# A change to a kernel

A Trainium2 kernel in Tile for eight cores. Each change is traced through the code before it is run; then its result is given, and at the end why.

## The inputs

From the reference program:

~~~python
D_MODEL = 2048
BATCH = 1
SEQ = 256
DEPTH = 2
N_EVEN = (DEPTH + 1) // 2
N_ODD = DEPTH // 2
EPS = 1e-6
A_HEADS = 8
A_QK_DIM = 64
A_V_DIM = 2 * A_QK_DIM
A_QK_WIDTH = A_HEADS * 2 * A_QK_DIM
A_WIDTH = A_HEADS * A_V_DIM
ROPE_THETA = 500000.0
ROPE_DIM = A_QK_DIM // 4
Q_BLOCK = 128
B_GROUPS = 8
B_GROUP_DIM = 128
B_WIDTH = B_GROUPS * B_GROUP_DIM
B_CHUNK = 128
EVEN_IN = 2 * A_QK_WIDTH + A_WIDTH + 2 * B_WIDTH
EVEN_OUT = A_WIDTH + B_WIDTH
C_EXPAND = 128
C_HEADS = D_MODEL // C_EXPAND
C_DK = C_EXPAND
C_DV = D_MODEL // C_HEADS
C_WIDTH = C_HEADS * C_DK
C_CHUNK = 64
ODD_IN = 5 * C_WIDTH
FFN_HIDDEN = ((8 * D_MODEL // 3 + 255) // 256) * 256
kernel_name = "hybrid_diffattn_gmlp_hgrn2_encoder"
_first_inputs = setup_float32
_narrow_inputs = setup_float32
~~~

The reference program's inputs, by name, type and shape, before any split over the cores:

~~~text
x: bfloat16 [1, 256, 2048]
mix_norm: bfloat16 [2, 2048]
even_w_in: bfloat16 [1, 2048, 5120]
even_w_out: bfloat16 [1, 2048, 2048]
diff_lq1: bfloat16 [1, 64]
diff_lk1: bfloat16 [1, 64]
diff_lq2: bfloat16 [1, 64]
diff_lk2: bfloat16 [1, 64]
diff_subln: bfloat16 [1, 128]
gmlp_ln_g: bfloat16 [1, 1024]
gmlp_ln_b: bfloat16 [1, 1024]
gmlp_w_s: bfloat16 [1, 8, 128, 128]
gmlp_b_s: bfloat16 [1, 8, 128]
hgrn_w_in: bfloat16 [1, 2048, 10240]
hgrn_w_out: bfloat16 [1, 2048, 2048]
hgrn_lower_bounds: bfloat16 [2, 2, 2048]
hgrn_g_norm: bfloat16 [1, 2048]
ffn_norm: bfloat16 [2, 2048]
ffn_w_gate: bfloat16 [2, 2048, 5632]
ffn_w_up: bfloat16 [2, 2048, 5632]
ffn_w_down: bfloat16 [2, 5632, 2048]
final_norm: bfloat16 [2048]
~~~

## The kernel

This version passes the check below. Parts that the changes do not touch are left out, as marked.

~~~python
import math
import ml_dtypes
import numpy as np
import concourse.bass as bass
from concourse import mybir
ALL = ("core_a", "core_b", "hbm")
GROUPS = [list(range(8))]
EPS = 1e-6
D = 2048
def input_shard_spec():
    return {
        "even_w_out": (None, None, ALL),
        "hgrn_w_out": (None, None, ALL),
        "ffn_w_gate": (None, None, ALL),
        "ffn_w_up": (None, None, ALL),
        "ffn_w_down": (None, ALL, None),
        "ffn_norm": (None, ALL),
        "gmlp_ln_g": (None, ALL),
        "gmlp_ln_b": (None, ALL),
        "gmlp_w_s": (None, ALL, None, None),
        "gmlp_b_s": (None, ALL, None),
        "hgrn_lower_bounds": (None, None, ALL),
# ... lines 23 to 38 left out
def kernel(tc, ins, outs):
    nc = tc.nc
    bf, f32, u32 = mybir.dt.bfloat16, mybir.dt.float32, mybir.dt.uint32
    A = mybir.ActivationFunctionType
    O = mybir.AluOpType
    X = mybir.AxisListType.X
    SYNC = mybir.DependencyInfo(mybir.DependencyClass.Sync, mybir.DependencyReason.DATA)
# ... lines 46 to 54 left out
    ):
        def bank(shape=(128, 512), dt=f32):
            return pp.tile(list(shape), dt, tag="bank", name="bank", bufs=7)
        def tbank():
            return bank((128, 1024), bf)
        def b4(name, shape, dt):
            return sp.tile(list(shape), dt, name=name, tag="b4", bufs=5)
        def c2(name, shape, dt):
            return sp.tile(list(shape), dt, name=name, tag="c2", bufs=8)
        def c1(name, shape, dt):
            return sp.tile(list(shape), dt, name=name, tag="c1", bufs=12)
        def ra(name, shape):
            return wp.tile(list(shape), bf, name=name, tag="ra", bufs=10)
        def rb(name):
            return wp.tile([128, 16, 256], bf, name=name, tag="rb", bufs=4)
        stream = []
        NP = 16
        FREE = 6
        DEPTH = 5
        after = []
        def wload(dst, src):
            dma = nc.sync.dma_start(out=dst, in_=src)
            if after:
                tc.add_manual_dep(dma.ins, after.pop().ins.name, SYNC, reason="after")
            if len(stream) >= FREE:
                tc.add_manual_dep(dma.ins, stream[-DEPTH].ins.name, SYNC, reason="pace")
            stream.append(dma)
        def wload_k(dst, src, step):
            for k in range(0, dst.shape[1], step):
                wload(dst[:, k:k + step, :], src[:, k:k + step, :])
# ... lines 85 to 88 left out
        mk = sp.tile([128, 4, 128], bf, name="mk")
        nc.scalar.dma_start(out=mk[:, 0, :], in_=masks_d[:, 0:128])
        pra = sp.tile([16, 128], bf, name="pra")
        nc.scalar.dma_start(out=pra[:], in_=ins["mix_norm"][0, :].rearrange("(a b) -> a b", b=128))
        def w0_sec(dst, s, k0, nk):
            wload(dst, ins["even_w_in"][0, k0 * 128:(k0 + nk) * 128, s * 1024:(s + 1) * 1024].rearrange("(k p) c -> p k c", p=128)[:, :, bass.ds(pid * 128, 128)])
# ... lines 95 to 109 left out
        rope = sp.tile([128, 2, 2, 16], f32, name="rope")
        nc.scalar.dma_start(out=rope[:].rearrange("p a b c -> p (a b c)"), in_=rope_d[:, :])
        prow = sp.tile([NP, 128], bf, name="prow")
        nc.gpsimd.dma_start(out=prow[4:5, :], in_=ins["gmlp_b_s"][0, :, :])
        nc.gpsimd.dma_start(out=prow[5:6, :], in_=ins["diff_subln"][0:1, :])
        ws = sp.tile([128, 128], bf, name="ws")
        nc.gpsimd.dma_start(out=ws[:], in_=ins["gmlp_w_s"][0, 0, :, :])
        prow1 = sp.tile([1, 512], bf, name="prow1")
        nc.gpsimd.dma_start(out=prow1[:, 0:128], in_=ins["gmlp_ln_g"][0:1, :])
        nc.gpsimd.dma_start(out=prow1[:, 128:256], in_=ins["gmlp_ln_b"][0:1, :])
        for n, key in enumerate(("diff_lq1", "diff_lq2", "diff_lk1", "diff_lk2")):
            nc.gpsimd.dma_start(out=prow1[:, 256 + n * 64:320 + n * 64], in_=ins[key][0:1, :])
        nc.gpsimd.dma_start(out=prow[0:4, :], in_=ins["ffn_norm"][:, :].rearrange("l (a b) -> (l a) b", b=128))
        nc.gpsimd.dma_start(out=prow[6:8, :], in_=ins["hgrn_g_norm"][0, :].rearrange("(a b) -> a b", b=128))
        nc.gpsimd.dma_start(out=prow[8:16, :], in_=ins["hgrn_lower_bounds"][:, :, :].rearrange("d l (a b) -> (d l a) b", b=128))
        prm = sp.tile([2, 128], bf, name="prm")
        nc.sync.dma_start(out=prm[:], in_=ins["mix_norm"][1, :].rearrange("(r a b) -> r a b", a=2, b=128)[bass.ds(pid, 1), :, :].rearrange("r a b -> (r a) b"))
        nc.sync.dma_start(out=mk[:, 1:4, :].rearrange("p a b -> p (a b)"), in_=masks_d[:, 128:512])
        xres = sp.tile([128, 2, 256], bf, name="xres")
        nc.sync.dma_start(out=xres[:], in_=ins["x"][0, :, :].rearrange("(t p) d -> p t d", p=128)[:, :, bass.ds(pid * 256, 256)])
        def load_cols(name, key, l=0):
            w = rb(name)
            wload_k(w[:], ins[key][l, :, :].rearrange("(k p) c -> p k c", p=128), 4)
            return w
        def load_sec(s):
            w = rb("w1")
            wload_k(w[:], ins["hgrn_w_in"][0, :, s * 2048:(s + 1) * 2048].rearrange("(k p) c -> p k c", p=128)[:, :, bass.ds(pid * 256, 256)], 4)
            return w
        def load_gu(l, key, g):
            c = ra("wgu", [128, 4, 704])
            wload_k(c[:], ins[key][l, g * 512:(g + 1) * 512, :].rearrange("(k p) c -> p k c", p=128), 1)
            return c
        def load_d(l, n):
            c = ra("wd", [128, 6, 512])
            cs = slice(n * 512, (n + 1) * 512)
            wload_k(c[:, 0:4, :], ins["ffn_w_down"][l, 0:512, cs].rearrange("(k p) c -> p k c", p=128), 2)
            wload(c[0:96, 4:6, :], ins["ffn_w_down"][l, 512:704, cs].rearrange("(k p) c -> p k c", p=96))
            return c
        ET = mybir.EngineType
# ... lines 149 to 151 left out
        wbank = pp.tile([128, 512], f32, tag="warm", name="warm", bufs=1)
        onesb = sp.tile([1, 128], bf, name="onesb")
        nc.gpsimd.memset(onesb[:], 1.0)
        def warm(n):
            for _ in range(n):
                nc.tensor.matmul(wbank[:, :], ident, mk[:].rearrange("p a b -> p (a b)"), start=True, stop=True)
        mhalf = sp.tile([128, 4], f32, name="mhalf")
        nc.gpsimd.memset(mhalf[:], -0.5)
        onesf = sp.tile([128, 128], f32, name="onesf")
        nc.gpsimd.memset(onesf[:], 1.0)
        LV = [128, 64, 32, 16]
        def rstd_of(ss, scale, n=1):
            v = sp.tile([128, n], f32, name="rv", tag=f"rv{n}", bufs=4)
            nc.vector.tensor_scalar(out=v[:], in0=ss, scalar1=scale, scalar2=EPS, op0=O.mult, op1=O.add)
            r = sp.tile([128, n], f32, name="rs", tag=f"rs{n}", bufs=6)
            nc.gpsimd.tensor_tensor(out=r[:], in0=v[:], in1=mhalf[:, 0:n], op=O.pow)
            return r
        junk = sp.tile([128, 256], bf, name="junk")
        jbig = b4("jbig", [128, 2048], bf)
        ssx = sp.tile([128, 2], f32, name="ssx")
# ... lines 172 to 174 left out
        gmx = sp.tile([128, 16], f32, name="gmx")
        nc.vector.tensor_copy(out=gmx[:], in_=pps[:, 0:16])
        xT = [b4(f"xT{q}", [128, 8, 256], bf) for q in range(2)]
        for t in range(2):
            nc.scalar.activation(out=jbig[:], in_=x_sb[t][:], func=A.Square, accum_out=ssx[:, t:t + 1])
        def x_turn(t, q):
            tp = tbank()
            for i in range(8):
                k = q * 8 + i
                nc.tensor.transpose(tp[:, i * 128:(i + 1) * 128], x_sb[t][:, k * 128:(k + 1) * 128], ident)
            nc.vector.tensor_tensor(
                out=xT[q][:, :, t * 128:(t + 1) * 128],
                in0=tp[:].rearrange("p (a b) -> p a b", b=128),
                in1=gmx[:, q * 8:(q + 1) * 8].unsqueeze(2).to_broadcast([128, 8, 128]), op=O.mult)
# ... lines 189 to 193 left out
        def xs(k, t):
            return xT[k // 8][:, k % 8, t * 128:(t + 1) * 128]
        def even_proj(bs, rhs, n, ks=range(16)):
            for k in ks:
                for t in range(2):
                    nc.tensor.matmul(bs[t][:, 0:n], xs(k, t), rhs(k), start=(k == 0), stop=(k == 15))
        rxh = sp.tile([128, 2], f32, name="rxh")
        nc.vector.tensor_scalar_mul(out=rxh[:], in0=rx[:], scalar1=0.5)
        G1, G2 = 4 * 0.044715, 2 * 0.7978845608028654
        def gelu_a(name, bs):
            zh = c1("zh" + name, [128, 2, 128], f32)
            sq = c1("sq" + name, [128, 2, 128], f32)
            for t in range(2):
                nc.scalar.mul(out=zh[:, t, :], in_=bs[t][:, 0:128], mul=rxh[:, t:t + 1])
            nc.scalar.activation(out=sq[:], in_=zh[:], func=A.Square)
            return zh, sq
        def gelu_b(zh, sq):
            nc.vector.tensor_scalar(out=sq[:], in0=sq[:], scalar1=G1, scalar2=1.0, op0=O.mult, op1=O.add)
            nc.vector.tensor_tensor(out=sq[:], in0=sq[:], in1=zh[:], op=O.mult)
        def gelu_c(zh, sq):
            nc.scalar.activation(out=sq[:], in_=sq[:], func=A.Tanh, scale=G2)
        def gelu_d(dst, zh, sq):
            f2 = lambda a: a.rearrange("p t c -> p (t c)")
            nc.vector.scalar_tensor_tensor(out=f2(dst[:]), in0=f2(sq[:]), scalar=1.0, in1=f2(zh[:]), op0=O.add, op1=O.mult)
        def two(a):
            return a.rearrange("p t c -> p (t c)")
# ... lines 220 to 226 left out
        stat = sp.tile([128, 4], f32, name="stat")
        nc.vector.tensor_reduce(out=stat[:, 0:2], in_=vbg[:], axis=X, op=O.add)
        for t in range(2):
            nc.scalar.activation(out=junk[:, 0:128], in_=vbg[:, t, :], func=A.Square, accum_out=stat[:, 2 + t:3 + t])
        gstat = sp.tile([128, 8, 4], f32, name="gstat")
        with tc.collective(replica_groups=GROUPS, shared_outs=[gstat[:]], sems=1) as cc:
            inc = cc.remote_dma_broadcast_einops(gstat[:], stat[:], remote_sem=cc.sems[0], repeat="R p f -> S p R f")
            cc.wait_inc(cc.sems[0], inc, acquire=[gstat[:]])
        QT, KT = {}, {}
        for B in LV:
            QT[B] = sp.tile([128, 4, 128], bf, name=f"QT{B}")
            KT[B] = sp.tile([128, 4, 128], bf, name=f"KT{B}")
            nc.gpsimd.memset(QT[B][:], 0.0)
            nc.gpsimd.memset(KT[B][:], 0.0)
        pqk = [bank(), bank()]
        wqk = lambda k: w_qk[k // 8][:, k % 8, :, :].rearrange("p s c -> p (s c)")
        even_proj(pqk, wqk, 256, range(8))
        par = sp.tile([128, 18], f32, name="par")
# ... lines 245 to 251 left out
        wst = sp.tile([128, 128], bf, name="wst")
# ... lines 253 to 255 left out
        subln8 = sp.tile([128, 1], f32, name="subln8")
        nc.vector.tensor_scalar_mul(out=subln8[:], in0=par[:, 5:6], scalar1=0.8)
        lam = sp.tile([128, 1], f32, name="lam")
        lpr = sp.tile([128, 128], f32, name="lpr")
        nc.vector.tensor_tensor(out=lpr[:], in0=bpar[:, 256:384], in1=bpar[:, 384:512], op=O.mult)
        lsum = sp.tile([128, 2], f32, name="lsum")
        nc.vector.tensor_reduce(out=lsum[:], in_=lpr[:].rearrange("p (a b) -> p a b", a=2), axis=X, op=O.add)
        lexp = sp.tile([128, 2], f32, name="lexp")
        nc.scalar.activation(out=lexp[:], in_=lsum[:], func=A.Exp)
        lam_init = 0.8 - 0.6 * math.exp(-0.3 * 0)
        nc.vector.tensor_scalar(out=lam[:], in0=lexp[:, 0:1], scalar1=lexp[:, 1:2], scalar2=lam_init, op0=O.subtract, op1=O.add)
# ... lines 267 to 271 left out
        ra_ = sp.tile([128, 8, 16], f32, name="ra_")
        rb_ = sp.tile([128, 8, 16], f32, name="rb_")
        v4 = lambda a: a.rearrange("p (t g) d -> p t g d", t=2)
        rp = lambda n, a, b: rope[:, n, :, a:b].unsqueeze(2).to_broadcast([128, 2, 4, b - a])
        nc.vector.tensor_tensor(out=v4(ra_[:]), in0=v4(qk16[:, :, 0:16]), in1=rp(0, 0, 16), op=O.mult)
        nc.vector.tensor_tensor(out=v4(rb_[:, :, 0:8]), in0=v4(qk16[:, :, 8:16]), in1=rp(1, 0, 8), op=O.mult)
        nc.vector.tensor_tensor(out=v4(rb_[:, :, 8:16]), in0=v4(qk16[:, :, 0:8]), in1=rp(1, 8, 16), op=O.mult)
        nc.vector.tensor_tensor(out=qk16[:, :, 0:16], in0=ra_[:], in1=rb_[:], op=O.add)
        pv = [bank(), bank()]
        even_proj(pv, lambda k: w_v[:, k, :], 128, range(8))
        tq = tbank()
        for n in range(2):
            for t in range(2):
                nc.tensor.transpose(tq[:, n * 256 + t * 128:n * 256 + (t + 1) * 128], qk[:, t, n * 128:(n + 1) * 128], ident)
        qkT = c1("qkT", [128, 2, 256], bf)
        nc.vector.tensor_copy(out=qkT[:].rearrange("p a b -> p (a b)"), in_=tq[:, 0:512])
        gs = sp.tile([128, 4], f32, name="gs")
        nc.vector.tensor_reduce(out=gs[:], in_=gstat[:].rearrange("p r f -> p f r"), axis=X, op=O.add)
        mu = sp.tile([128, 4], f32, name="mu")
        nc.vector.tensor_scalar_mul(out=mu[:], in0=gs[:], scalar1=1.0 / 1024)
        var = sp.tile([128, 2], f32, name="var")
        nc.vector.tensor_tensor(out=var[:], in0=mu[:, 0:2], in1=mu[:, 0:2], op=O.mult)
        nc.vector.tensor_tensor(out=var[:], in0=mu[:, 2:4], in1=var[:], op=O.subtract)
        rv = rstd_of(var[:], 1.0, 2)
        sc = [[bank(), bank()] for _ in range(2)]
        mx = sp.tile([128, 4], f32, name="mx")
        nmx = sp.tile([128, 4], f32, name="nmx")
        pr = c2("pr", [128, 4, 256], bf)
        sm = sp.tile([128, 4], f32, name="sm")
        for t in range(2):
            for c in range(2):
                nc.tensor.matmul(sc[t][c][:, 0:256], qkT[c * 64:(c + 1) * 64, 0, t * 128:(t + 1) * 128], qkT[c * 64:(c + 1) * 64, 1, :], start=True, stop=True)
        even_proj(pv, lambda k: w_v[:, k, :], 128, range(8, 16))
        for n in range(4):
            nc.vector.tensor_reduce(out=mx[:, n:n + 1], in_=sc[n // 2][n % 2][:, 0:256], axis=X, op=O.max)
            nc.vector.tensor_scalar_mul(out=nmx[:, n:n + 1], in0=mx[:, n:n + 1], scalar1=-0.125)
        for n in range(4):
            nc.scalar.activation(out=pr[:, n, :], in_=sc[n // 2][n % 2][:, 0:256], func=A.Exp, scale=0.125, bias=nmx[:, n:n + 1], accum_out=sm[:, n:n + 1])
        v = c1("v", [128, 2, 128], bf)
        for t in range(2):
            nc.scalar.mul(out=v[:, t, :], in_=pv[t][:, 0:128], mul=rx[:, t:t + 1])
        ri = sp.tile([128, 4], f32, name="ri")
        rl = sp.tile([128, 2], f32, name="rl")
        att = c1("att", [128, 2, 256], bf)
        oa = sp.tile([128, 2, 128], bf, name="oa")
        sso = sp.tile([128, 2], f32, name="sso")
        aT = c1("aT", [128, 2, 2, 128], bf)
        def diff(t):
            nc.vector.reciprocal(out=ri[:, 2 * t:2 * t + 2], in_=sm[:, 2 * t:2 * t + 2])
            nc.vector.tensor_scalar(out=rl[:, t:t + 1], in0=ri[:, 2 * t + 1:2 * t + 2], scalar1=lam[:], scalar2=None, op0=O.mult)
            p1 = c1("p1", [128, 256], f32)
            nc.vector.tensor_scalar(out=p1[:], in0=pr[:, 2 * t + 1, :], scalar1=rl[:, t:t + 1], scalar2=None, op0=O.mult)
            nc.vector.scalar_tensor_tensor(out=att[:, t, :], in0=pr[:, 2 * t, :], scalar=ri[:, 2 * t:2 * t + 1], in1=p1[:], op0=O.mult, op1=O.subtract)
        def diff_turn(t):
            ta = tbank()
            for j in range(2):
                nc.tensor.transpose(ta[:, j * 128:(j + 1) * 128], att[:, t, j * 128:(j + 1) * 128], ident)
            nc.scalar.copy(out=aT[:, t].rearrange("p a b -> p (a b)"), in_=ta[:, 0:256])
        def diff_av(t):
            op = bank()
            for j in range(2):
                nc.tensor.matmul(op[:, 0:128], aT[:, t, j, :], v[:, j, :], start=(j == 0), stop=(j == 1))
            nc.scalar.activation(out=junk[:, 128:256], in_=op[:, 0:128], func=A.Square, accum_out=sso[:, t:t + 1])
            return op
        diff(0)
        vbn = c1("vbn", [128, 2, 128], bf)
        tmp = c1("vtmp", [128, 2, 128], f32)
        for t in range(2):
            nc.vector.tensor_scalar(out=tmp[:, t, :], in0=vbg[:, t, :], scalar1=mu[:, t:t + 1], scalar2=rv[:, t:t + 1], op0=O.subtract, op1=O.mult)
        row = lambda a, b: bpar[:, a:b].unsqueeze(1).to_broadcast([128, 2, 128])
        nc.gpsimd.tensor_tensor(out=tmp[:], in0=tmp[:], in1=row(0, 128), op=O.mult)
        nc.gpsimd.tensor_tensor(out=vbn[:], in0=tmp[:], in1=row(128, 256), op=O.add)
        diff(1)
        pu = [bank(), bank()]
        even_proj(pu, lambda k: w_u[:, k, :], 128, range(8))
        diff_turn(0)
        even_proj(pu, lambda k: w_u[:, k, :], 128, range(8, 16))
        zu, su_ = gelu_a("u", pu)
        op0 = diff_av(0)
        diff_turn(1)
        gelu_b(zu, su_)
        gelu_c(zu, su_)
        op1 = diff_av(1)
        svp = bank()
        nc.tensor.matmul(svp[:, 0:256], wst[:], two(vbn[:]), start=True, stop=True)
        ro0 = rstd_of(sso[:, 0:1], 1.0 / 128)
        u = c1("u", [128, 2, 128], f32)
        gelu_d(u, zu, su_)
        nc.vector.tensor_scalar(out=oa[:, 0, :], in0=op0[:, 0:128], scalar1=ro0[:], scalar2=None, op0=O.mult)
        ro1 = rstd_of(sso[:, 1:2], 1.0 / 128)
        def allgather(dst, src, t):
            with tc.collective(replica_groups=GROUPS, shared_outs=[dst[:]], sems=1, stream=("ag", t)) as cc:
                inc = cc.remote_dma_broadcast_einops(dst[:].bitcast(u32), src[:].bitcast(u32), remote_sem=cc.sems[0], repeat="R p f -> S p R f")
                cc.wait_inc(cc.sems[0], inc, acquire=[dst[:]])
        def gtile(t):
            return sp.tile([128, 8, 258], bf, name="gat", tag=f"gat{t}", bufs=2)
        def ptile(t):
            return sp.tile([128, 258], bf, name="pay", tag=f"pay{t}", bufs=2)
        def stat_col(pay):
            return pay[:, 256:258].bitcast(f32)
        def gstat_rstd(g):
            s = sp.tile([128, 1], f32, name="gss", tag="gss", bufs=4)
            nc.vector.tensor_reduce(out=s[:], in_=g[:, :, 256:258].bitcast(f32).rearrange("p r o -> p o r"), axis=X, op=O.add)
            return rstd_of(s[:], 1.0 / D)
        h = sp.tile([128, 2, 256], f32, name="h")
        identf = sp.tile([128, 128], f32, name="identf")
        nc.gpsimd.tensor_copy(out=identf[:], in_=ident)
        def new_h(t, acc, res, scale=None):
            hb, pay = c1("hb", [128, 256], bf), ptile(t)
            jk = c1("jk", [128, 256], bf)
            if res is None:
                nc.scalar.copy(out=hb[:], in_=acc[:, 0:256])
                nc.vector.tensor_copy(out=h[:, t, :], in_=acc[:, 0:256])
                nc.scalar.activation(out=jk[:], in_=acc[:, 0:256], func=A.Square, accum_out=stat_col(pay))
                return hb, pay
            sc_ = 1.0 if scale is None else scale[:]
            nc.vector.scalar_tensor_tensor(out=hb[:], in0=acc[:, 0:256], scalar=sc_, in1=res, op0=O.mult, op1=O.add)
            nc.vector.scalar_tensor_tensor(out=h[:, t, :], in0=acc[:, 0:256], scalar=sc_, in1=res, op0=O.mult, op1=O.add)
            nc.scalar.activation(out=jk[:], in_=h[:, t, :], func=A.Square, accum_out=stat_col(pay))
            return hb, pay
        def send_h(t, hp, gcol):
            hb, pay = hp
            g = gtile(t)
            tp = tbank()
            for j in range(2):
                nc.tensor.transpose(tp[:, j * 128:(j + 1) * 128], hb[:, j * 128:(j + 1) * 128], ident)
            for j in range(2):
                nc.vector.tensor_scalar(out=pay[:, j * 128:(j + 1) * 128], in0=tp[:, j * 128:(j + 1) * 128], scalar1=par[:, gcol + j:gcol + j + 1], scalar2=None, op0=O.mult)
            allgather(g, pay, t)
            return g
        ob = sp.tile([128, 2, 128], bf, name="ob")
        nc.vector.scalar_tensor_tensor(out=two(ob[:]), in0=svp[:, 0:256], scalar=par[:, 4:5], in1=two(u[:]), op0=O.add, op1=O.mult)
        nc.vector.tensor_scalar(out=oa[:, 1, :], in0=op1[:, 0:128], scalar1=ro1[:], scalar2=None, op0=O.mult)
        mg = []
        for t in range(2):
            pay, g = ptile(t), gtile(t)
            tp = tbank()
            nc.tensor.transpose(tp[:, 0:128], oa[:, t, :], ident)
            nc.tensor.transpose(tp[:, 128:256], ob[:, t, :], ident)
            nc.vector.tensor_scalar(out=pay[:, 0:128], in0=tp[:, 0:128], scalar1=subln8[:], scalar2=None, op0=O.mult)
            nc.scalar.copy(out=pay[:, 128:256], in_=tp[:, 128:256])
            nc.gpsimd.memset(stat_col(pay), 0.0)
            allgather(g, pay, t)
            mg.append(g)
        wo0 = load_cols("wo0", "even_w_out")
        wg0 = [load_gu(0, "ffn_w_gate", g) for g in range(4)]
        wu0 = [load_gu(0, "ffn_w_up", g) for g in range(4)]
        wd0 = [load_d(0, n) for n in range(2)]
        pps = tbank()
        nc.tensor.transpose(pps[:, 0:2], prm[:, :], ident[0:2, 0:2])
        nc.vector.tensor_copy(out=par[:, 16:18], in_=pps[:, 0:2])
        pl = par[:, 8:16].rearrange("p (d l h) -> p d l h", d=2, l=2)
        ldiff = sp.tile([128, 2, 2], f32, name="ldiff")
        nc.vector.tensor_tensor(out=ldiff[:], in0=pl[:, :, 1, :], in1=pl[:, :, 0, :], op=O.subtract)
        lbt = sp.tile([128, 4], f32, name="lbt")
        nc.scalar.activation(out=lbt[:], in_=ldiff[:].rearrange("p d h -> p (d h)"), func=A.Tanh, scale=0.5)
        fs = sp.tile([128, 4], f32, name="fs")
        fb = sp.tile([128, 4], f32, name="fb")
        nc.vector.tensor_scalar(out=fs[:], in0=lbt[:], scalar1=-0.25, scalar2=0.25, op0=O.mult, op1=O.add)
        lb = sp.tile([128, 4], f32, name="lb")
        fs2 = sp.tile([128, 4], f32, name="fs2")
        nc.vector.tensor_scalar(out=lb[:], in0=lbt[:], scalar1=0.5, scalar2=0.5, op0=O.mult, op1=O.add)
        nc.vector.tensor_scalar(out=fs2[:], in0=lbt[:], scalar1=-0.5, scalar2=0.5, op0=O.mult, op1=O.add)
        nc.vector.tensor_scalar(out=fb[:], in0=lbt[:], scalar1=0.25, scalar2=0.75, op0=O.mult, op1=O.add)
        nc.scalar.preload_act_table_set("silu_and_others")
        def out_proj(hp, g, w, evn, ks, res=None):
            if res is not None:
                nc.tensor.matmul(hp[:, 0:256], ident, res, start=True, stop=False)
            for k in ks:
                r, j = k // 2, k % 2
                nc.tensor.matmul(hp[:, 0:256], g[:, r, j * 128:(j + 1) * 128], w[:, j * 8 + r if evn else k, :], start=(k == 0 and not evn), stop=(k == 15))
        def out_projs(mg, w, res, gcol):
            hp = [bank(), bank()]
            out_proj(hp[0], mg[0], w, True, range(16), res[:, 0, :])
            hb0 = new_h(0, hp[0], None)
            out_proj(hp[1], mg[1], w, True, range(6), res[:, 1, :])
            g0 = send_h(0, hb0, gcol)
            out_proj(hp[1], mg[1], w, True, range(6, 16))
            hb1 = new_h(1, hp[1], None)
            warm(2)
            g1 = send_h(1, hb1, gcol)
            return [g0, g1]
        warm(6)
        hg = out_projs(mg, wo0, xres, 0)
        warm(4)
        class Ffn:
            def __init__(self, hg):
                self.hg, self.sg, self.rs, self.hT = hg, [None, None], [None, None], [None, None]
            def proj(self, t, w, n, b, ks=range(16)):
                for k in ks:
                    i = nc.tensor.matmul(b[:, 0:352], self.hg[t][:, k // 2, (k % 2) * 128:(k % 2 + 1) * 128], w[k // 4][:, k % 4, n * 352:(n + 1) * 352], start=(k == 0), stop=(k == 15))
                return i
            def gate(self, t, w, hooks={}):
                self.rs[t] = gstat_rstd(self.hg[t])
                bs = [bank(), bank()]
                self.sg[t] = sp.tile([128, 704], bf, name="sg", tag="sg", bufs=2)
                for k in range(16):
                    for n in range(2):
                        self.last = self.proj(t, w, n, bs[n], [k])
                    if k in hooks:
                        hooks[k]()
                for n in range(2):
                    nc.scalar.activation(out=self.sg[t][:, n * 352:(n + 1) * 352], in_=bs[n][:, 0:352], func=A.Silu, scale=self.rs[t][:])
            def up(self, t, w, hooks={}):
                self.hid = sp.tile([128, 704], bf, name="hid", tag="hid", bufs=2)
                for n in range(2):
                    b = bank()
                    for k in range(16):
                        self.proj(t, w, n, b, [k])
                        if n == 0 and k in hooks:
                            hooks[k]()
                    nc.vector.scalar_tensor_tensor(out=self.hid[:, n * 352:(n + 1) * 352], in0=b[:, 0:352], scalar=self.rs[t][:], in1=self.sg[t][:, n * 352:(n + 1) * 352], op0=O.mult, op1=O.mult)
            def turn_a(self, t):
                self.tp = tbank()
                for k in range(2):
                    nc.tensor.transpose(self.tp[:, k * 128:(k + 1) * 128], self.hid[:, k * 128:(k + 1) * 128], ident)
                self.hT[t] = sp.tile([128, 768], bf, name="hT", tag="hT", bufs=2)
                nc.scalar.copy(out=self.hT[t][:, 0:256], in_=self.tp[:, 0:256])
            def turn_b(self, t):
                tp = tbank()
                for k in range(2, 4):
                    nc.tensor.transpose(tp[:, k * 128 - 256:k * 128 - 128], self.hid[:, k * 128:(k + 1) * 128], ident)
                for k in range(2):
                    nc.tensor.transpose(tp[0:96, 256 + k * 128:384 + k * 128], self.hid[:, 512 + k * 96:608 + k * 96], ident)
                nc.vector.tensor_copy(out=self.hT[t][:, 256:512], in_=tp[:, 0:256])
                nc.scalar.copy(out=self.hT[t][0:96, 512:768], in_=tp[0:96, 256:512])
            def turn(self, t):
                self.turn_a(t)
                self.turn_b(t)
            def down(self, t, wd, ns):
                if 0 in ns:
                    self.snd, self.rcv = b4("snd", [128, 8, 256], bf), b4("rcv", [128, 8, 256], bf)
                snd, rcv = self.snd, self.rcv
                for n in ns:
                    b = bank()
                    for k in range(6):
                        kp = 128 if k < 4 else 96
                        nc.tensor.matmul(b[:, :], self.hT[t][0:kp, k * 128:(k + 1) * 128], wd[n][0:kp, k, :], start=(k == 0), stop=(k == 5))
                    dst = snd[:, 2 * n:2 * n + 2, :].rearrange("p a b -> p (a b)")
                    if n % 2:
                        nc.vector.tensor_copy(out=dst, in_=b[:, :])
                    else:
                        nc.scalar.copy(out=dst, in_=b[:, :])
                if 3 in ns:
                    with tc.collective(replica_groups=GROUPS, shared_outs=[rcv[:]], sems=1, stream=("aa", t)) as cc:
                        inc = cc.remote_dma_broadcast_einops(rcv[:], snd[:], remote_sem=cc.sems[0], rearrange="R p S f -> S p R f")
                        cc.wait_inc(cc.sems[0], inc, acquire=[rcv[:]])
                return rcv
        def fold(rcv, t=None):
            b = bank()
            if t is not None:
                nc.tensor.matmul(b[:, 0:256], identf[:], h[:, t, :], start=True, stop=False)
            for s in range(8):
                nc.tensor.matmul(b[:, 0:256], ident, rcv[:, s, :], start=(s == 0 and t is None), stop=(s == 7))
            return b
        f = Ffn(hg)
        f.gate(0, wg0)
        f.up(0, wu0)
        f.gate(1, wg0, {5: lambda: f.turn(0)})
        wd0 += [load_d(0, n) for n in (2, 3)]
        wf = [load_sec(2), load_sec(1)][::-1]
        wq = load_sec(0)
        wgs = load_sec(4)
        rcA = f.down(0, wd0, range(4))
        f.up(1, wu0)
        f.turn_a(1)
        fa = fold(rcA, 0)
        f.turn_b(1)
        hbA = new_h(0, fa, None)
        f.down(1, wd0, [0])
        hgA = send_h(0, hbA, 16)
        rcB = f.down(1, wd0, [1, 2, 3])
        wg1 = [load_gu(1, "ffn_w_gate", g) for g in range(4)]
        def projT(g, b, off, w, cs=(0, 1), ks=range(16)):
            for c in cs:
                for k in ks:
                    nc.tensor.matmul(b[:, (off + c) * 128:(off + c + 1) * 128], w[:, k, c * 128:(c + 1) * 128],
                                     g[:, k // 2, (k % 2) * 128:(k % 2 + 1) * 128], start=(k == 0), stop=(k == 15))
        def proj_tok(g, w, b=None, ks=range(16)):
            b = b or bank()
            for k in ks:
                nc.tensor.matmul(b[:, 0:256], g[:, k // 2, (k % 2) * 128:(k % 2 + 1) * 128], w[:, k, :], start=(k == 0), stop=(k == 15))
            return b
        def rep(a, n):
            return a[:].unsqueeze(1).to_broadcast([128, n, 128])
        vt = sp.tile([128, 2, 256], bf, name="vt")
        sgl = sp.tile([128, 2, 256], bf, name="sgl")
        class Scan:
            pass
        def scan_new(t, g):
            o = Scan()
            o.g, o.t = g, t
            o.bf_ = bank()
            return o
        def scan_rstd(o):
            o.r = gstat_rstd(o.g)
        def scan_diag(o):
            o.dg = c1("dg", [128, 128], f32)
            nc.vector.tensor_scalar(out=o.dg[:], in0=identf[:], scalar1=o.r[:], scalar2=None, op0=O.mult)
        def scan_spread(o):
            b = bank()
            nc.tensor.matmul(b[:, 0:128], onesf[:], o.dg[:], start=True, stop=True)
            o.rbc = sp.tile([128, 128], f32, name="rbc", tag="rbc", bufs=2)
            nc.vector.tensor_copy(out=o.rbc[:], in_=b[:, 0:128])
        def scan_gates_a(o):
            zf = c2("zf", [128, 4, 128], f32)
            nc.vector.tensor_tensor(out=zf[:], in0=o.bf_[:].rearrange("p (a b) -> p a b", a=4), in1=rep(o.rbc, 4), op=O.mult)
            return zf
        def scan_gates_b(o, zf):
            o.sf = c2("sf", [128, 4, 128], f32)
            nc.scalar.activation(out=o.sf[:], in_=zf[:], func=A.Tanh, scale=0.5)
        def scan_gates(o):
            scan_gates_b(o, scan_gates_a(o))
        def scan_q_a(o, b=None):
            if b is None:
                b = bank()
                projT(o.g, b, 0, wq)
            zq = c1("zq", [128, 2, 128], f32)
            nc.vector.tensor_tensor(out=zq[:], in0=b[:, 0:256].rearrange("p (a b) -> p a b", a=2), in1=rep(o.rbc, 2), op=O.mult)
            return zq
        def scan_q_b(o, zq):
            o.qs = sp.tile([128, 2, 128], bf, name="qs", tag="qs", bufs=2)
            nc.scalar.activation(out=o.qs[:], in_=zq[:], func=A.Silu)
        def lv_gate(o, ns):
            if 0 in ns:
                o.f = c2("f", [128, 4, 128], f32)
            for n in ns:
                nc.vector.tensor_scalar(out=o.f[:, n, :], in0=o.sf[:, n, :], scalar1=fs[:, n:n + 1], scalar2=fb[:, n:n + 1], op0=O.mult, op1=O.add)
        def lv_init(o):
            o.kk = sp.tile([128, 4, 128], bf, name="kk", tag="kk", bufs=2)
            o.C = sp.tile([128, 4, 130], f32, name="C", tag="C", bufs=2)
            nc.gpsimd.memset(o.C[:, :, 0:2], 0.0)
            o.Ds, o.Es = {}, {}
            o.lf = c2("lf", [128, 4, 128], f32)
        def lv_kk(o, n0, n1):
            nc.gpsimd.tensor_scalar(out=o.kk[:, n0:n1, :], in0=o.f[:, n0:n1, :], scalar1=-1.0, scalar2=1.0, op0=O.mult, op1=O.add)
        def lv_log(o, n0, n1):
            nc.scalar.activation(out=o.lf[:, n0:n1, :], in_=o.f[:, n0:n1, :], func=A.Ln)
        def lv_scan(o, d):
            for n in (2 * d, 2 * d + 1):
                nc.vector.tensor_tensor_scan(out=o.C[:, n, 1 + d:129 + d], data0=o.lf[:, n, :], data1=o.lf[:, n, :], initial=0.0, op0=O.add, op1=O.bypass)
        def sig(dst, z):
            nc.scalar.activation(out=dst, in_=z, func=A.Exp, scale=-1.0)
            nc.scalar.activation(out=dst, in_=dst, func=A.Ln, bias=onesf[:, 0:1])
            nc.scalar.activation(out=dst, in_=dst, func=A.Exp, scale=-1.0)
        def half_z(o, b):
            z = c1("zh", [128, 2, 128], f32)
            nc.vector.tensor_tensor(out=z[:], in0=b[:, 0:256].rearrange("p (a b) -> p a b", a=2), in1=rep(o.rbc, 2), op=O.mult)
            nc.vector.tensor_scalar_max(out=z[:], in0=z[:], scalar1=-80.0)
            return z
        def half_f(o, d, z):
            for n in range(2):
                m = 2 * d + n
                nc.vector.tensor_scalar(out=o.f[:, m, :], in0=z[:, n, :], scalar1=fs2[:, m:m + 1], scalar2=lb[:, m:m + 1], op0=O.mult, op1=O.add)
        def lv_D(o, B):
            Dt = c2("Dt", [128, 4, 128], f32)
            eng = nc.gpsimd if B in (64, 16) or (B == 8 and o.t == 1) else nc.vector
            eng.tensor_tensor(out=Dt[:].rearrange("p g (n b) -> p g n b", b=B), in0=o.C[:, :, 1:129].rearrange("p g (n b) -> p g n b", b=B),
                              in1=o.C[:, :, B // 2:129:B].unsqueeze(3).to_broadcast([128, 4, 128 // B, B]), op=O.subtract)
            o.Ds[B] = Dt
        def lv_clamp(o):
            for Dt in (o.Ds[8],):
                nc.vector.tensor_scalar(out=Dt[:], in0=Dt[:], scalar1=40.0, scalar2=-40.0, op0=O.min, op1=O.max)
        def lv_cross_exp(o, d):
            if d != 0:
                o.E = sp.tile([128, 4, 128], bf, name="EX", tag="EX", bufs=2)
            if o.t == 0:
                for n in range(2 * d, 2 * d + 2):
                    e = 128 + n // 2
                    nc.scalar.activation(out=o.E[:, n, :], in_=o.C[:, n, 1:129], func=A.Exp, scale=-1.0, bias=o.C[:, n, e:e + 1])
            else:
                nc.scalar.activation(out=o.E[:, 2 * d:2 * d + 2, :], in_=o.C[:, 2 * d:2 * d + 2, 1:129], func=A.Exp)
        def lv_cross_k(o):
            o.KX = sp.tile([128, 2, 128], bf, name="KX", tag="KX", bufs=2)
            kd = o.t
            nc.vector.tensor_tensor(out=o.KX[:], in0=o.kk[:, 2 * kd:2 * kd + 2, :], in1=o.E[:, 2 * kd:2 * kd + 2, :], op=O.mult)
        def lv_cross_q(o):
            o.QX = sp.tile([128, 2, 128], bf, name="QX", tag="QX", bufs=2)
            qd = 1 - o.t
            nc.vector.tensor_tensor(out=o.QX[:], in0=o.qs[:], in1=o.E[:, 2 * qd:2 * qd + 2, :], op=O.mult)
        def lv_exp(o, B):
            if B == 8:
                o.E1 = c1("E", [128, 4, 128], bf)
                o.E2 = c1("E", [128, 4, 128], bf)
                nc.scalar.activation(out=o.E1[:], in_=o.Ds[8][:], func=A.Exp)
                nc.scalar.activation(out=o.E2[:], in_=o.Ds[8][:], func=A.Exp, scale=-1.0)
                return
            H = B // 2
            El = c1("E", [128, 4, 128], bf)
            Dv = o.Ds[B][:].rearrange("p g (n b) -> p (g n) b", b=B)
            Ev = El[:].rearrange("p g (n b) -> p (g n) b", b=B)
            nc.scalar.activation(out=Ev[:, :, 0:H], in_=Dv[:, :, 0:H], func=A.Exp, scale=-1.0)
            nc.scalar.activation(out=Ev[:, :, H:B], in_=Dv[:, :, H:B], func=A.Exp)
            o.Es[B] = El
        def lv_mul(o, B):
            if B == 8:
                o.Q8 = c1("Q8", [128, 4, 128], bf)
                o.K8 = c1("K8", [128, 4, 128], bf)
                for d, (eq, ek) in enumerate(((o.E1, o.E2), (o.E2, o.E1))):
                    gsl = slice(2 * d, 2 * d + 2)
                    nc.vector.tensor_tensor(out=o.Q8[:, gsl, :], in0=o.qs[:], in1=eq[:, gsl, :], op=O.mult)
                    nc.vector.tensor_tensor(out=o.K8[:, gsl, :], in0=o.kk[:, gsl, :], in1=ek[:, gsl, :], op=O.mult)
                return
            H = B // 2
            v4_ = lambda a: a.rearrange("p g (n b) -> p g n b", b=B)
            E4, Q4, K4, q4, k4 = v4_(o.Es[B][:]), v4_(QT[B][:]), v4_(KT[B][:]), v4_(o.qs[:]), v4_(o.kk[:])
            for d in range(2):
                gsl = slice(2 * d, 2 * d + 2)
                qsl = slice(H, B) if d == 0 else slice(0, H)
                ksl = slice(0, H) if d == 0 else slice(H, B)
                nc.vector.tensor_tensor(out=Q4[:, gsl, :, qsl], in0=q4[:, :, :, qsl], in1=E4[:, gsl, :, qsl], op=O.mult)
                nc.vector.tensor_tensor(out=K4[:, gsl, :, ksl], in0=k4[:, gsl, :, ksl], in1=E4[:, gsl, :, ksl], op=O.mult)
        def scan_score_copy(o):
            o.S = sp.tile([128, 4, 128], bf, name="S128", tag="S128", bufs=2)
            nc.scalar.copy(out=o.S[:].rearrange("p a b -> p (a b)"), in_=o.bS[:])
        def scan_scores(o, nw=0):
            t = o.t
            b = bank()
            for n in range(4):
                nc.tensor.matmul(b[:, n * 128:(n + 1) * 128], KT[128][:, n, :], QT[128][:, n, :], start=(n == 0), stop=False, skip_group_check=True)
            warm(nw)
            for B in (64, 32):
                for n in range(4):
                    for a in range(128 // B):
                        bs = slice(a * B, (a + 1) * B)
                        nc.tensor.matmul(b[a * B:(a + 1) * B, n * 128 + a * B:n * 128 + (a + 1) * B], KT[B][:, n, bs], QT[B][:, n, bs], start=False, stop=(B == 32 and n == 3 and a == 3), skip_group_check=True)
            o.bS = b
        def scan_scores2(o):
            b = bank()
            o.b16 = b
            for n in range(4):
                nc.tensor.matmul(b[:, n * 128:(n + 1) * 128], KT[16][:, n, :], QT[16][:, n, :], start=True, stop=True)
            b = bank()
            for n in range(4):
                nc.tensor.matmul(b[:, n * 128:(n + 1) * 128], o.K8[:, n, :], o.Q8[:, n, :], start=True, stop=True)
            o.b8 = b
        def scan_masks(o):
            o.S16 = sp.tile([128, 4, 128], bf, name="S16", tag="S16", bufs=2)
            nc.vector.tensor_tensor(out=o.S16[:], in0=o.b16[:].rearrange("p (a b) -> p a b", a=4), in1=mk[:, 1, :].unsqueeze(1).to_broadcast([128, 4, 128]), op=O.mult)
            o.S8 = sp.tile([128, 4, 128], bf, name="S8", tag="S8", bufs=2)
            nc.vector.tensor_tensor(out=o.S8[:].rearrange("p (d h) b -> p d h b", d=2), in0=o.b8[:].rearrange("p (d h b) -> p d h b", d=2, h=2),
                                    in1=mk[:, 2:4, :].unsqueeze(2).to_broadcast([128, 2, 2, 128]), op=O.mult)
        def vt_copy(o, b):
            nc.scalar.mul(out=vt[:, o.t, :], in_=b[:, 0:256], mul=o.r[:])
        def sgl_z(o, b):
            z = c1("zg", [128, 256], f32)
            nc.vector.tensor_scalar(out=z[:], in0=b[:, 0:256], scalar1=o.r[:], scalar2=-80.0, op0=O.mult, op1=O.max)
            return z
        def scan_av(o):
            t = o.t
            b = bank()
            for hh in range(2):
                ops = [(S_[:, 2 * d + hh, :], vt[:, t, hh * 128:(hh + 1) * 128]) for S_ in (o.S, o.S16, o.S8) for d in range(2)]
                dx = 0 if t == 1 else 1
                ops.insert(4, (SX[:, 2 * dx + hh, :], vt[:, 1 - t, hh * 128:(hh + 1) * 128]))
                for i, (l, r) in enumerate(ops):
                    nc.tensor.matmul(b[:, hh * 128:(hh + 1) * 128], l, r, start=(i == 0), stop=(i == len(ops) - 1))
            o.pay = ptile(t)
            o.og = c1("og", [128, 256], bf)
            nc.vector.tensor_tensor(out=o.og[:], in0=b[:, 0:256], in1=sgl[:, t, :], op=O.mult)
            nc.scalar.activation(out=junk[:], in_=b[:, 0:256], func=A.Square, accum_out=stat_col(o.pay))
        def scan_pay(o):
            g = gtile(o.t)
            tp = tbank()
            for j in range(2):
                nc.tensor.transpose(tp[:, j * 128:(j + 1) * 128], o.og[:, j * 128:(j + 1) * 128], ident)
            for j in range(2):
                nc.vector.tensor_scalar(out=o.pay[:, j * 128:(j + 1) * 128], in0=tp[:, j * 128:(j + 1) * 128], scalar1=par[:, 6 + j:7 + j], scalar2=None, op0=O.mult)
            allgather(g, o.pay, o.t)
            return g
        oA = scan_new(0, hgA)
        projT(oA.g, oA.bf_, 2, wf[1])
        scan_rstd(oA)
        scan_diag(oA)
        scan_spread(oA)
        projT(oA.g, oA.bf_, 0, wf[0], [0])
        foldB = fold(rcB)
        projT(oA.g, oA.bf_, 0, wf[0], [1])
        hbB = new_h(1, foldB, h[:, 1, :])
        hgB = send_h(1, hbB, 16)
        scan_gates(oA)
        bq = bank()
        projT(oA.g, bq, 0, wq)
        scan_q_b(oA, scan_q_a(oA, bq))
        lv_gate(oA, (0, 1))
        bgA = proj_tok(hgA, wgs, None, range(8))
        oB = Scan()
        oB.g, oB.t = hgB, 1
        scan_rstd(oB)
        lv_gate(oA, (2, 3))
        scan_diag(oB)
        b1 = bank()
        projT(oB.g, b1, 0, wf[1], [0])
# ... lines 765 to 806 left out
        SX = c1("SX", [128, 4, 128], bf)
        def cross(n0, k_, q_):
            b = bank()
            for n in range(2):
                nc.tensor.matmul(b[:, n * 128:(n + 1) * 128], k_[:, n, :], q_[:, n, :], start=True, stop=True)
            nc.scalar.copy(out=SX[:, n0:n0 + 2, :].rearrange("p a b -> p (a b)"), in_=b[:, 0:256])
        biA = proj_tok(hgA, wi)
        sig(eg[:], zg[:])
# ... lines 815 to 838 left out
        oB.qs = sp.tile([128, 2, 128], bf, name="qs", tag="qs", bufs=2)
# ... lines 840 to 876 left out
        def half_b_cross():
            scan_scores2(oB)
            cross(0, oA.KX, oB.QX)
            scan_masks(oB)
            nc.vector.tensor_tensor(out=sgl[:, 1, :], in0=zg[:], in1=eg[:], op=O.mult)
            nc.scalar.preload_act_table_set("silu_and_others")
        def half_b_av():
            scan_av(oB)
        def half_b_pay():
            mg.append(scan_pay(oB))
        fnb = sp.tile([128, 256], bf, name="fnb")
        nc.sync.dma_start(out=fnb[:], in_=ins["final_norm"][:].rearrange("(o d) -> o d", o=1)[:, bass.ds(pid * 256, 256)].to_broadcast([128, 256]))
        def finish_send(t, b):
            pay, g = ptile(t), gtile(t)
            nc.vector.tensor_tensor(out=pay[:, 0:256], in0=b[:, 0:256], in1=fnb[:], op=O.mult)
            jk = c1("jk", [128, 256], bf)
            nc.scalar.activation(out=jk[:], in_=b[:, 0:256], func=A.Square, accum_out=stat_col(pay))
            allgather(g, pay, t)
            return g
        def store(t, q, ot, eng):
            eng.dma_start(out=out[0, t * 128:(t + 1) * 128, q * 512:(q + 1) * 512], in_=ot.rearrange("p a b -> p (a b)"))
        def finish_out(t, g, r):
            ot = b4("ot", [128, 8, 256], bf)
            nc.vector.tensor_scalar(out=ot[:, 0:4, :], in0=g[:, 0:4, 0:256], scalar1=r[:], scalar2=None, op0=O.mult)
            nc.scalar.mul(out=ot[:, 4:8, :], in_=g[:, 4:8, 0:256], mul=r[:])
            for e in range(4):
                store(t, e, ot[:, 2 * e:2 * e + 2, :], nc.sync)
        PC = ((0, 192), (192, 256))
        def last_down(f, wd, gA):
            t = 1
            rcv = []
            for i, (c0, c1_) in enumerate(PC):
                w = c1_ - c0
                snd, rc = b4("snd", [128, 8, w], bf), b4("rcv", [128, 8, w], bf)
                for m in range(c0, c1_, 64):
                    b = bank()
                    for k in range(6):
                        kp = 128 if k < 4 else 96
                        for n in range(4):
                            nc.tensor.matmul(b[:, n * 128:(n + 1) * 128], f.hT[t][0:kp, k * 128:(k + 1) * 128],
# ... lines 917 to 930 left out
        def last_send(rcv):
# ... lines 932 to 942 left out
            for i, (c0, c1_) in enumerate(PC):
                w = c1_ - c0
                b = fb_[i]
                for s in range(8):
                    nc.tensor.matmul(b[:, 0:w], ident, rcv[i][:, s, :], start=False, stop=(s == 7))
                nc.scalar.activation(out=jk[:, c0:c1_], in_=b[:, 0:w], func=A.Square, accum_out=st[:, i:i + 1])
                nc.vector.tensor_tensor(out=pays[i][:, 0:w], in0=b[:, 0:w], in1=fnb[:, c0:c1_], op=O.mult)
                g = sp.tile([128, 8, (192, 68)[i]], bf, name="gl", tag="gat1", bufs=2)
# ... lines 951 to 955 left out
        def last_out(gs_):
            t = 1
            s2 = sp.tile([128, 1], f32, name="s2")
# ... lines 959 to 961 left out
            for q in range(4):
                sl = slice(2 * q, 2 * q + 2)
                for i, (c0, c1_) in enumerate(PC):
                    if q == 3:
                        nc.scalar.mul(out=ot[:, sl, c0:c1_], in_=gs_[i][:, sl, 0:c1_ - c0], mul=r[:])
                    else:
                        nc.vector.tensor_scalar(out=ot[:, sl, c0:c1_], in0=gs_[i][:, sl, 0:c1_ - c0], scalar1=r[:], scalar2=None, op0=O.mult)
                store(t, q, ot[:, sl, :], nc.scalar if q == 3 else nc.sync)
        f = Ffn(hg)
        wd1 = []
        def late():
            after.append(f.last)
            wu1.append(load_gu(1, "ffn_w_up", 3))
            wd1.extend(load_d(1, n) for n in range(2))
# ... lines 976 to 978 left out
        def out_b():
            ro = gstat_rstd(mg[1])
            out_proj(hp1, mg[1], wo1, False, range(16))
            hb1.append(new_h(1, hp1, h[:, 1, :], ro))
        def send_b():
            hg[1] = send_h(1, hb1[0], 2)
# ... lines 985 to 997 left out
~~~

## The check

Each version is built for the chip and then run in the instruction-level simulator with its race detector on. The run must end, and the outputs must be finite and agree with the reference within bounds. A version can fail by a data race, a semaphore race, a deadlock, NaN or inf, wrong values, a read of memory that it has not written, or a refusal by the build. The simulator fills memory that was never written with NaN and refuses most reads of bytes that still belong to an earlier tile. Tile gives a tile its slot at its first write; tiles of one tag take their slots in the order in which the code first writes them, while other ready work may be reordered; a deadlock over slots is found when the kernel is built.

## Change 1, to the kernel above

~~~diff
--- before.py
+++ after.py
@@ -433,6 +433,8 @@
         nc.vector.tensor_scalar(out=lb[:], in0=lbt[:], scalar1=0.5, scalar2=0.5, op0=O.mult, op1=O.add)
         nc.vector.tensor_scalar(out=fs2[:], in0=lbt[:], scalar1=-0.5, scalar2=0.5, op0=O.mult, op1=O.add)
         nc.vector.tensor_scalar(out=fb[:], in0=lbt[:], scalar1=0.25, scalar2=0.75, op0=O.mult, op1=O.add)
+        nc.gpsimd.memset(lbt[:, 0:1], 2.0 ** -23)
+        tiny = lbt[:, 0:1]
         nc.scalar.preload_act_table_set("silu_and_others")
         def out_proj(hp, g, w, evn, ks, res=None):
             if res is not None:
@@ -606,7 +608,7 @@
         def lv_kk(o, n0, n1):
             nc.gpsimd.tensor_scalar(out=o.kk[:, n0:n1, :], in0=o.f[:, n0:n1, :], scalar1=-1.0, scalar2=1.0, op0=O.mult, op1=O.add)
         def lv_log(o, n0, n1):
-            nc.scalar.activation(out=o.lf[:, n0:n1, :], in_=o.f[:, n0:n1, :], func=A.Ln)
+            nc.scalar.activation(out=o.lf[:, n0:n1, :], in_=o.f[:, n0:n1, :], func=A.Ln, bias=tiny if o.t == 0 else 0.0)
         def lv_scan(o, d):
             for n in (2 * d, 2 * d + 1):
                 nc.vector.tensor_tensor_scan(out=o.C[:, n, 1 + d:129 + d], data0=o.lf[:, n, :], data1=o.lf[:, n, :], initial=0.0, op0=O.add, op1=O.bypass)
~~~

### Trace

1. The diff, in order.
 - Hunk 1, after the four `tensor_scalar` lines for `fs`, `lb`, `fs2` and `fb`: adds `nc.gpsimd.memset(lbt[:, 0:1], 2.0 ** -23)` and the Python name `tiny = lbt[:, 0:1]`. It touches column 0 of the SBUF tile `lbt`, [128, 4] fp32. There is no new tile, tag, PSUM bank or explicit semaphore.
 - Hunk 2, `lv_log`: adds `bias=tiny if o.t == 0 else 0.0` to the Ln activation, which reads `o.f[:, n0:n1, :]` and writes `o.lf[:, n0:n1, :]`.

2. Does the memset destroy values of `lbt` that are still needed? `lbt` is written by `nc.scalar.activation(out=lbt[:], ..., func=A.Tanh, scale=0.5)`. Its printed readers are the lines with `out=fs[:]`, `out=lb[:]`, `out=fs2[:]` and `out=fb[:]`, all on the Vector engine and all before the memset in the code. Each copies a full result into its own tile. Later uses take `fs[:, n:n + 1]`, `fb[:, n:n + 1]`, `fs2[:, m:m + 1]` and `lb[:, m:m + 1]`, never `lbt`. Every printed reader has its value before column 0 is replaced.

3. Could GpSimd overwrite column 0 while Vector still reads it? The engines run separately, so program text alone orders nothing. All accesses go through the same pool tile, so write-after-read edges run from the four Vector reads to the memset, and a write-after-write edge runs from the Tanh. Reordering of ready work cannot move the memset ahead of these. The semaphores for such edges are generated, and none of these instructions lies in a critical section. No unordered pair appears.

4. Does Ln read the constant, or the old tanh? `tiny` is a slice of `lbt`, so its bias read is recorded as a read of the same tile. `lv_log` is only defined further down and called after the memset has been traced. The edge is GpSimd write to Scalar read, for all 128 partitions. All bytes in `[:, 0:1]` are written, so there is no NaN fill. `lbt` has its own name and hence its own tag; no other printed tile uses that tag, so no successor claims the slot.

5. Could the new GpSimd wait close a cycle? The memset waits for Tanh and four Vector operations, which depend on `ldiff`, `par` and the parameter loads. None of these printed producers needs a later GpSimd instruction. The following GpSimd work, such as `lv_init` and `lv_kk`, comes later in the same queue and only starts after the memset. The Ln waits on an earlier memset. The edges run forward.

6. Operand legality. The bias is fp32, [128, 1], in SBUF, at a 4-byte-aligned start, with 128 partitions like `o.f`. The Trainium skill's ScalarE page states that bias may be an immediate or a [128,1] per-partition pointer operand. The input is [128, n1-n0, 128] fp32, so the one value broadcasts along the free dimensions. The memset writes SBUF, which GpSimd may access. For `o.t == 1` the bias is the immediate 0.0, adding nothing to Ln's argument. `oA = scan_new(0, hgA)` sets t to 0, and `oB.t = 1` is set explicitly, so the attribute exists for both.

7. Does adding 2^-23, about 1.19e-7, spoil the numbers for half A? There `f = fs * tanh(z/2) + fb`, with `fs = 0.25 - 0.25*lbt` and `fb = 0.75 + 0.25*lbt`, so f runs from `0.5 + 0.5*lbt` to 1.
 - At f = 1, the log becomes about +1.2e-7 instead of 0.
 - At f = 0.5, the log moves by 2.4e-7.
 - `lv_scan` sums 128 of these: at most about 3.1e-5 for f at or above 0.5.

 Exponentials of differences of C then shift by about 3e-5 relatively, far below the 2^-9 rounding of the bf16 tiles `E`, `EX` and `QX`. For a very small f, the decay is already nearly zero, and the added constant keeps Ln finite. `kk = 1 - f` is unchanged because `o.f` is not written. A slightly positive log gives an exponential barely above 1, so no overflow follows.

8. Activation table and timing: the function stays Ln, so no new table set is needed. A pointer bias adds a read but no output or accumulator.

9. Forecast: the riskiest new access is the memset on a tile whose earlier columns feed four Vector reads. It is closed by the order after `out=fb[:]` and tracked accesses to one tile. The second risk, the altered logarithm, stays around 3e-5. No printed line leads to a failure; the version is expected to pass.

Verdict before the run: it passes the check (chance of passing: 95 in 100).

### Result

The version passed the check.

## Why change 1 passed

A near version was refused by the build:

~~~text
ValueError: Not enough space for pool "sp" with 115.875 kb per partition, max_allocated=0 in MemoryType.SB. There was 115.84375 kb per partition left
Pool allocated at kernel.py:64
~~~

From that version to this one:

~~~diff
--- before.py
+++ after.py
@@ -429,6 +429,4 @@
         fb = sp.tile([128, 4], f32, name="fb")
         nc.vector.tensor_scalar(out=fs[:], in0=lbt[:], scalar1=-0.25, scalar2=0.25, op0=O.mult, op1=O.add)
-        tiny = sp.tile([128, 1], f32, name="tiny")
-        nc.gpsimd.memset(tiny[:], 2.0 ** -23)
         lb = sp.tile([128, 4], f32, name="lb")
         fs2 = sp.tile([128, 4], f32, name="fs2")
@@ -436,4 +434,6 @@
         nc.vector.tensor_scalar(out=fs2[:], in0=lbt[:], scalar1=-0.5, scalar2=0.5, op0=O.mult, op1=O.add)
         nc.vector.tensor_scalar(out=fb[:], in0=lbt[:], scalar1=0.25, scalar2=0.75, op0=O.mult, op1=O.add)
+        nc.gpsimd.memset(lbt[:, 0:1], 2.0 ** -23)
+        tiny = lbt[:, 0:1]
         nc.scalar.preload_act_table_set("silu_and_others")
         def out_proj(hp, g, w, evn, ks, res=None):
@@ -609,5 +609,5 @@
             nc.gpsimd.tensor_scalar(out=o.kk[:, n0:n1, :], in0=o.f[:, n0:n1, :], scalar1=-1.0, scalar2=1.0, op0=O.mult, op1=O.add)
         def lv_log(o, n0, n1):
-            nc.scalar.activation(out=o.lf[:, n0:n1, :], in_=o.f[:, n0:n1, :], func=A.Ln, bias=tiny[:, 0:1] if o.t == 0 else 0.0)
+            nc.scalar.activation(out=o.lf[:, n0:n1, :], in_=o.f[:, n0:n1, :], func=A.Ln, bias=tiny if o.t == 0 else 0.0)
         def lv_scan(o, d):
             for n in (2 * d, 2 * d + 1):
~~~

The change needs one fp32 constant per partition for the Ln bias of half A, and the place where it could most easily break is space. The near version took a tile of its own, `tiny = sp.tile([128, 1], f32, name="tiny")`. Its build stopped with pool "sp" at 115.875 kb against 115.84375 kb left: 0.03125 kb, or 32 bytes, too much per partition. A [128, 1] fp32 tile holds 4 bytes per partition. Tile pads an SBUF tile to 32 bytes per partition, which equals the whole overrun, and `tiny` is the only tile that the diff below the message removes.

This version writes `nc.gpsimd.memset(lbt[:, 0:1], 2.0 ** -23)` and names that column `tiny`, so the pool gains no tile.

The reuse is sound because `lbt` is spent there. The four Vector lines that write `fs`, `lb`, `fs2` and `fb` stand before the memset, and later code reads those results. Tile tracks accesses to the tile, so the memset waits for the four reads and the Ln waits for the memset. In the near version's order, with the memset before `lb`, `fs2` and `fb` are formed, using `lbt` would have spoiled them; the diff moves it below `fb`.

On a chip. No chip run of this version is shown, and a pass in the simulator leaves that open.

The trace in hindsight. The forecast was right. Steps 2 to 4 decided the reuse: last reads of `lbt`, then the write, then the Ln reads. Step 1's "no new tile" closes the space risk that stopped the near version, though the trace did not name that risk. Step 7's numbers hold: the log shifts by about 1.2e-7 at f = 1 and 2.4e-7 at f = 0.5, and 128 * 2.4e-7 is about 3.1e-5, which the step limits to f at or above 0.5. Step 5 says too much in "only starts after the memset": ready work may be reordered, so the memset of `o.C` in `lv_init`, which touches another tile, could be placed ahead of it. The conclusion that no cycle forms does not need that claim. The small-f case in step 7 rested on a guess about decay, since the inputs are not printed; the run settles that the values stay within bounds. Step 2 covered printed readers only.

To carry over. When a small constant goes into a nearly full pool, check whether a new tile still fits after padding; if it reuses a spent tile instead, check that every read of the old values stands before the overwrite and every read of the constant after it.
